# A change to a kernel

A Trainium2 kernel in Tile. Each change is traced through the code before it is run; then its result is given, and at the end why.

## The inputs

From the reference program:

~~~python
D_MODEL = 1024
BATCH = 1
SEQ = 512
DEPTH = 2
GRID_W = 64
CTX_LEN = 256
HEAD_DIM = 64
N_HEADS = D_MODEL // HEAD_DIM
HEADS_A = N_HEADS // 2
HEADS_B = N_HEADS - HEADS_A
GQA_GROUP = 4
KV_A = HEADS_A // GQA_GROUP
KV_B = HEADS_B // GQA_GROUP
WINDOW = 128
Q_BLOCK = 128
HEADS_C = D_MODEL // (2 * HEAD_DIM)
FFN_HIDDEN = ((8 * D_MODEL // 3 + 255) // 256) * 256
ROPE_THETA = 10000.0
EPS = 1e-6
NEG_INF = -1e30
N_EVEN = (DEPTH + 1) // 2
N_ODD = DEPTH // 2
EVEN_IN = (HEADS_A + 2 * KV_A + HEADS_B + 2 * KV_B) * HEAD_DIM
EVEN_OUT = (HEADS_A + HEADS_B) * HEAD_DIM
ODD_IN = 3 * 2 * HEADS_C * HEAD_DIM
ODD_OUT = HEADS_C * 2 * HEAD_DIM
kernel_name = "hybrid_dit_window_axial_diff_prefix"
_drawn_inputs = setup_inputs
def setup_inputs(seed: int = 0) -> dict:
    key = jax.random.key(seed)
    ks = jax.random.split(key, 26)
    f32 = jnp.float32
    def nrm(k, shape, s):
        return jax.random.normal(k, shape, f32) * s
    def gain(k, shape):
        return 1.0 + 0.02 * jax.random.normal(k, shape, f32)
    D, F, d = D_MODEL, FFN_HIDDEN, HEAD_DIM
    return {
        "x": nrm(ks[0], (BATCH, SEQ, D), 1.0),
        "c": nrm(ks[1], (BATCH, D), 1.0),
        "ctx": nrm(ks[2], (BATCH, CTX_LEN, D), 1.0),
        "c_ctx": nrm(ks[3], (D,), 1.0),
        "mod_w": nrm(ks[4], (DEPTH, D, 6 * D), 0.5 * D ** -0.5),
        "mod_b": nrm(ks[5], (DEPTH, 6 * D), 0.02),
        "norm_mix_w": gain(ks[6], (DEPTH, D)),
        "norm_ffn_w": gain(ks[7], (DEPTH, D)),
        "ev_w_in": nrm(ks[8], (N_EVEN, D, EVEN_IN), D ** -0.5),
        "ev_w_out": nrm(ks[9], (N_EVEN, EVEN_OUT, D), EVEN_OUT ** -0.5),
        "ev_qn_a": gain(ks[10], (N_EVEN, d)),
        "ev_kn_a": gain(ks[11], (N_EVEN, d)),
        "ev_qn_b": gain(ks[12], (N_EVEN, d)),
        "ev_kn_b": gain(ks[13], (N_EVEN, d)),
        "ev_sink_a": nrm(ks[14], (N_EVEN, HEADS_A), 0.5),
        "od_w_in": nrm(ks[15], (N_ODD, D, ODD_IN), D ** -0.5),
        "od_w_out": nrm(ks[16], (N_ODD, ODD_OUT, D), ODD_OUT ** -0.5),
        "od_qn": gain(ks[17], (N_ODD, d)),
        "od_kn": gain(ks[18], (N_ODD, d)),
        "od_lq1": nrm(ks[19], (N_ODD, d), 0.1),
        "od_lk1": nrm(ks[20], (N_ODD, d), 0.1),
        "od_lq2": nrm(ks[21], (N_ODD, d), 0.1),
        "od_lk2": nrm(ks[22], (N_ODD, d), 0.1),
        "od_subln": gain(ks[23], (N_ODD, 2 * d)),
        "ffn_w_in": nrm(ks[24], (DEPTH, D, 2 * F), D ** -0.5),
        "ffn_w_out": nrm(ks[25], (DEPTH, F, D), F ** -0.5),
    }
def setup_inputs(seed=0):
    import zlib
    import numpy as np
    out = dict(_drawn_inputs(seed))
    spreads = {}
    factors = {'norm_mix_w': 8.0,
     'norm_ffn_w': 6.625,
     'ev_qn_a': 8.0,
     'ev_kn_a': 8.0,
     'ev_qn_b': 8.0,
     'ev_kn_b': 8.0,
     'ev_sink_a': 8.0,
     'od_qn': 8.0,
     'od_kn': 8.0,
     'od_lq1': 8.0,
     'od_lk1': 8.0,
     'od_lq2': 37.516,
     'od_lk2': 8.0,
     'od_subln': 197.35}
    for name, (base, spread) in spreads.items():
        noise = np.random.default_rng([zlib.crc32(name.encode()), seed]).standard_normal(out[name].shape)
        drawn = base * np.exp(spread * noise) if base else spread * noise
        out[name] = __import__('jax').numpy.asarray(drawn.astype(out[name].dtype))
    for name, factor in factors.items():
        out[name] = (out[name] * factor).astype(out[name].dtype)
    return out
~~~

## The kernel

This version passes the check below. Parts that the changes do not touch are left out, as marked.

~~~python
import math
from contextlib import ExitStack, contextmanager
import numpy as np
import concourse.bass as bass
import concourse.tile as tile
from concourse import mybir
from concourse._compat import with_exitstack
F32 = mybir.dt.float32
F32R = mybir.dt.float32r
BF16 = mybir.dt.bfloat16
AF = mybir.ActivationFunctionType
ALU = mybir.AluOpType
AX = mybir.AxisListType
AP = bass.AP
P = 128
D = 1024
KT = D // P
SEQ = 512
CTX = 256
NT = (SEQ + CTX) // P
NTX = SEQ // P
TOK = SEQ + CTX
HD = 64
FFN = 2816
NF = FFN // P
EPS = 1e-6
NEG = -1e30
GRID_W = 64
THETA = 10000.0
CTX_FIRST = (4, 5, 0, 1, 2, 3)
WBUF = 5
PBUF = 4
MODS0 = (0, 2, 2, 0)
LAM_INIT = 0.8 - 0.6 * math.exp(-0.3)
C_ID, C_S2, C_ONE, C_S4 = 0, 128, 130, 258
C_N = C_S4 + 4
def swap_pairs(ap):
    dims = [list(d) for d in ap.ap]
    step, n = dims[-1]
    return AP(ap.tensor, ap.offset + step, dims[:-1] + [[2 * step, n // 2], [-step, 2]])
def bc(ap, pos, n):
    dims = [list(d) for d in ap.ap]
    return AP(ap.tensor, ap.offset, dims[:pos] + [[0, n]] + dims[pos:])
def dram_rows(ap, n=P):
    return AP(ap.tensor, ap.offset, [[0, n]] + [list(d) for d in ap.ap])
@with_exitstack
def backbone(es: ExitStack, tc: tile.TileContext, x, c, ctx, c_ctx, mod_w, mod_b, norm_mix_w, norm_ffn_w,
             ev_w_in, ev_w_out, ev_qn_a, ev_kn_a, ev_qn_b, ev_kn_b, ev_sink_a,
             od_w_in, od_w_out, od_qn, od_kn, od_lq1, od_lk1, od_lq2, od_lk2, od_subln,
             ffn_w_in, ffn_w_out, consts, masks, rope, out):
    nc = tc.nc
    PSUM = bass.MemoryType.PSUM
    cp = es.enter_context(tc.tile_pool(name="cp", bufs=1))
    keep = es.enter_context(tc.tile_pool(name="keep", bufs=1))
    small = es.enter_context(tc.tile_pool(name="small", bufs=6))
    dram = es.enter_context(tc.tile_pool(name="dram", bufs=1, space=bass.MemoryType.DRAM))
    p_1 = es.enter_context(tc.tile_pool(name="p_1", bufs=1, space=PSUM))
    p_sc = None
    turn = {"acc": 0, "tr": 0, "sum": 0}
    def phase_pool(name, side="left", **kw):
        return tc.tile_pool(name=name, bufs=1, side=side, reuse_waits="tile", **kw)
    class Pool:
        def __init__(self, name, side="left", **kw):
            self.cm = phase_pool(name, side, **kw)
            self.pool = self.cm.__enter__()
        def close(self):
            self.cm.__exit__(None, None, None)
    def raw_tile(shape, name):
        return keep.tile(shape, F32, name=name, tag="raw", bufs=2)
    def acc_tile(name, n=512, one=None):
        if one is None:
            one = turn["acc"] = 1 - turn["acc"]
        return p_1.tile([P, 512], F32, name=name, tag=f"acc{one}")[:, :n]
    def z_tile(name, shape):
        return acc_tile(name).rearrange("p (k c) -> p k c", c=P)
    def tr_tile(name, shape, dt=F32, one=None):
        if one is None:
            one = turn["tr"] = 1 - turn["tr"]
        return p_1.tile(shape, dt, name=name, tag=f"tr{one}")
    @contextmanager
    def behind(*names):
        with ExitStack() as st:
            for name in names:
                if name in turn:
                    st.enter_context(tc.issue_after(turn[name].ins))
            yield
# ... lines 87 to 129 left out
    def mod_steps(l, part, n, new_tile, pool, bank, wide=None, room=("modr", 1)):
# ... lines 131 to 135 left out
        for pc in range(pieces):
            w = new_tile([P, kp, width], "modw")
# ... lines 138 to 146 left out
        yield
# ... lines 148 to 153 left out
    def mod_chunk(*args, **kw):
        for _ in mod_steps(*args, **kw):
            pass
    def mod_stream(groups, pool, bank):
# ... lines 158 to 163 left out
        def load(g, c, pc):
# ... lines 165 to 168 left out
            raws.append((g, c, pc, w))
        def products(g, c, pc, w):
            streams = c[3]
            if not pc:
                accs[c] = [pool.tile([P, width], F32, name="ma", tag="ma", bufs=6) for _ in range(streams)]
# ... lines 174 to 191 left out
            if pc and c == g[-1]:
                full.append(g)
        def sums(g):
            every = [acc for c in g for acc in accs.pop(c)]
# ... lines 196 to 202 left out
            yield
# ... lines 204 to 211 left out
        while pieces or raws or full or rows:
            if rows:
                for _ in rows.pop():
                    pass
            if full:
                rows.append(sums(full.pop()))
                next(rows[0])
            if len(raws) == 2 or not pieces and raws:
                with behind("evac"):
                    products(*raws.pop(0))
            if pieces:
                load(*pieces.pop(0))
            yield
# ... lines 225 to 258 left out
    def norm_steps(t, xt, l, f, pool, tags=(("nh", 2), ("nhc", 2)), room=None, bank=tr_tile, to=None, pool_scale=False):
# ... lines 260 to 262 left out
        halves = hc if isinstance(hc, list) else [hc[:, 0:4], hc[:, 4:8]]
# ... lines 264 to 271 left out
        yield
# ... lines 273 to 287 left out
    def norm_hT(*args, **kw):
        with tc.high_priority(300):
            for _ in norm_steps(*args, **kw):
                pass
    def unit(pool, views, shape, bufs, name, sub=None, new_tile=raw_tile):
        raw = new_tile(shape, name + "r")
        for dst, src in views(raw):
            turn["load"] = nc.sync.dma_start(dst, src)
        p_hi, p_lo = pool if isinstance(pool, tuple) else (pool, pool)
        hi = p_hi.tile(shape, F32R, name=name + "h", tag="whi", bufs=bufs)
        lo = p_lo.tile(shape, F32R, name=name + "l", tag="wlo", bufs=bufs)
        with behind("pool_scale"):
            nc.scalar.copy(hi, raw)
            (sub or nc.vector).tensor_sub(lo, raw, f32(hi))
        return hi, lo
# ... lines 303 to 310 left out
        w = pool.tile([P, 2, HD], F32, name="rw", tag="rw")
# ... lines 312 to 324 left out
        nc.sync.dma_start(rp, rope)
        n = nq + nk
        w = pool.tile([P, 2, 2, HD], F32, name="rw", tag="rw")
        nc.sync.dma_start(w[:, 0, 0, :], dram_rows(wq))
        nc.sync.dma_start(w[:, 0, 1, :], dram_rows(wk))
        nc.vector.tensor_scalar(w[:, 0, 0, :], w[:, 0, 0, :], HD ** -0.5, None, ALU.mult)
        for j in range(2):
            nc.vector.tensor_copy(w[:, 1, j, :].rearrange("p (a b) -> p a b", b=2), swap_pairs(w[:, 0, j, :]))
        tb = pool.tile([P, NTX, 2, n, HD], F32, name="rt", tag="rt")
        wc = pool.tile([P, n, HD], F32, name="rc", tag="rc")
        for j, h0, m in ((0, 0, nq), (1, nq, nk)):
            nc.vector.tensor_copy(wc[:, h0:h0 + m], bc(w[:, 0, j, :], 1, m))
            for i in range(2):
                wj = bc(bc(w[:, i, j, :], 1, m), 1, NTX)
                nc.vector.tensor_tensor(tb[:, :, i, h0:h0 + m], bc(rp[:, :, i, :], 2, m), wj, ALU.mult)
        return wc, tb
    def rotate_all(raw, h0, n, t, wc, tb, pool):
        sq = pool.tile([P, n * HD], F32, name="sq", tag="qz", bufs=2)
        nc.scalar.activation(sq, raw, AF.Square)
        ss = small.tile([P, n], F32, name="qss", tag="qss")
        nc.vector.tensor_reduce(ss, sq.rearrange("p (h d) -> p h d", d=HD), AX.X, ALU.add)
        r = rsqrt(ss, n, 1.0 / HD, "q")
        y = pool.tile([P, n, HD], F32, name="qy", tag="qy", bufs=2)
        rh = raw.rearrange("p (h d) -> p h d", d=HD)
        if t >= NTX:
            nc.vector.tensor_tensor(y, rh, wc[:, h0:h0 + n], ALU.mult)
            return y, r
        z = pool.tile([P, n, HD], F32, name="qz", tag="qz", bufs=2)
        nc.vector.tensor_tensor(z.rearrange("p h (a b) -> p (h a) b", b=2),
                                swap_pairs(raw), tb[:, t, 1].rearrange("p h (a b) -> p (h a) b", b=2), ALU.mult)
        nc.vector.tensor_tensor(y, rh, tb[:, t, 0], ALU.mult)
        nc.vector.tensor_add(y, y, z)
        return y, r
    def rotate(raw, nq, nk, t, w, tb, pool):
        n = nq + nk
        sq = pool.tile([P, n * HD], F32, name="sq", tag="qz", bufs=2)
        nc.scalar.activation(sq, raw, AF.Square)
        ss = small.tile([P, n], F32, name="qss", tag="qss")
        nc.vector.tensor_reduce(ss, sq.rearrange("p (h d) -> p h d", d=HD), AX.X, ALU.add)
        r = rsqrt(ss, n, 1.0 / HD, "q")
        y = pool.tile([P, n, HD], F32, name="qy", tag="qy", bufs=2)
        rh = raw.rearrange("p (h d) -> p h d", d=HD)
        parts = [p for p in ((0, 0, nq), (1, nq, nk)) if p[2]]
        if t >= NTX:
            for j, h0, m in parts:
                nc.vector.tensor_tensor(y[:, h0:h0 + m], rh[:, h0:h0 + m], bc(w[:, j, :], 1, m), ALU.mult)
            return y, r
        z = pool.tile([P, n, HD], F32, name="qz", tag="qz", bufs=2)
        for j, h0, m in parts:
            sn = tb[:, j, t, 1, :].rearrange("p (a b) -> p a b", b=2)
            nc.vector.tensor_tensor(z[:, h0:h0 + m].rearrange("p h (a b) -> p h a b", b=2),
                                    swap_pairs(rh[:, h0:h0 + m]), bc(sn, 1, m), ALU.mult)
            nc.vector.tensor_tensor(y[:, h0:h0 + m], rh[:, h0:h0 + m], bc(tb[:, j, t, 0, :], 1, m), ALU.mult)
        nc.vector.tensor_add(y, y, z)
        return y, r
    def project(ps, t, ws, c0, c1, ks=range(KT)):
        hs = [tile_T(j, t) for j in range(2)]
        for k in ks:
            whi, wlo = ws[k // 2]
            a, b = whi[:, k % 2, c0:c1], wlo[:, k % 2, c0:c1]
            nc.tensor.matmul(ps, hs[0][:, k, :], a, start=k == 0, stop=False)
            nc.tensor.matmul(ps, hs[0][:, k, :], b, start=False, stop=False)
            nc.tensor.matmul(ps, hs[1][:, k, :], a, start=False, stop=k == KT - 1)
    def residual(xt, ps, g, n, pool=None, eng=nc.vector, rb=2):
        tmp = ps if pool is None else pool.tile([P, 512], F32, name="rtmp", tag="rtmp", bufs=rb)
        nc.vector.tensor_mul(tmp, ps, g[:, n * 512:(n + 1) * 512])
        eng.tensor_add(xt[:, n * 512:(n + 1) * 512], xt[:, n * 512:(n + 1) * 512], tmp)
    def split(pool, src, shape, tag, bufs):
        hi = pool.tile(shape, F32R, name=tag + "h", tag=tag + "h", bufs=bufs)
        lo = pool.tile(shape, F32R, name=tag + "l", tag=tag + "l", bufs=bufs)
        turn[tag] = nc.scalar.copy(hi, src), nc.vector.tensor_sub(lo, src, f32(hi))
        return hi, lo
# ... lines 397 to 413 stand in the diff
        qs = {}
        yield qs, kT, vv
        for t in CTX_FIRST:
            ps = acc_tile("inps", 384, one=0) if b or t in CTX_FIRST[-2:] else p_sc.pool.tile([P, 1024], F32, name="inps", tag="sc", bufs=2)[:, :384]
            project(ps, t, ws, 0, 384, range(4))
            yield
            project(ps, t, ws, 0, 384, range(4, KT))
            raw = wp.tile([P, 384], F32, name="qkv", tag="qkv", bufs=2)
            nc.scalar.copy(raw, ps)
            nc.gpsimd.tensor_copy(vv[:, t, :], raw[:, 320:384])
            y, r = rotate(raw[:, 0:320], 4, 1, t, wc, tb, wp)
            nc.gpsimd.tensor_tensor(y, y, bc(r, 2, HD), ALU.mult)
            qd = wp.tile([P, 4, 2, HD], F32R, name="qd", tag="qd", bufs=2)
            nc.scalar.copy(qd[:, :, 0, :], y[:, 0:4])
            nc.vector.tensor_sub(qd[:, :, 1, :], y[:, 0:4], f32(qd[:, :, 0, :]))
            kd = wp.tile([P, 2, 2, HD], F32R, name="kd", tag="kd", bufs=2)
            kb = bc(y[:, 4, :], 1, 2)
            nc.scalar.copy(kd[:, 0], kb)
            nc.gpsimd.tensor_sub(kd[:, 1], kb, f32(kd[:, 0]))
            def turn_q(t=t, qd=qd):
# ... lines 434 to 440 stand in the diff
                pk = tr_tile("kpt", [P, 2, P], F32R)
                for j in range(2):
                    nc.tensor.transpose(pk[:, j, :], kd[:, j].rearrange("p a d -> p (a d)"), identr)
                nc.scalar.copy(kT[:, :, t * P:(t + 1) * P], f32(pk))
            later += [turn_q, turn_k]
            yield
    def attend0(b, t, state, o_t, sink, negsink, mp):
        qs, kT, vv = state
        isA = b < 2
        if t >= NTX:
            xt0, nx = 0, 0
        elif isA:
            xt0 = max(t - 1, 0)
            nx = min(t + 2, NTX) - xt0
        else:
            xt0, nx = 0, NTX
        n = CTX + nx * P
        k0, k1 = xt0 * P, (xt0 + nx) * P
        vt = [4, 5] + list(range(xt0, xt0 + nx))
        masks = []
        if isA and nx and t > 0:
            masks.append((t - 1 - xt0, 0))
        if isA and nx and t < NTX - 1:
            masks.append((t + 1 - xt0, 1))
        P4 = mp.tile([P, 4, TOK], F32, name="Pt", tag="Pt", bufs=2)
        Pt = [P4[:, h, :] for h in range(4)]
        for hp in range(2):
            nm = small.tile([P, 2], F32, name="nm", tag="nm")
            sm = small.tile([P, 2], F32, name="sm", tag="sm")
            hs = 4 * b + 2 * hp
            for hh in range(2):
                sc = p_sc.pool.tile([P, 1024], F32, name="sc", tag="sc", bufs=2)
                q = qs[t][:, 2 * hp + hh, :]
                for s0, c0, c1, last in ((256, SEQ, TOK, True), (512, k0, k1, not masks))[:2 if nx else 1]:
                    for j in range(2):
                        nc.tensor.matmul(sc[:, s0:s0 + c1 - c0], q, kT[:, j, c0:c1], start=j == 0, stop=bool(j and last))
                for a, (kk, mk) in enumerate(masks):
                    nc.tensor.matmul(sc[:, 512 + kk * P:512 + (kk + 1) * P], identb, maskb[:, mk, :],
                                     start=False, stop=a == len(masks) - 1)
                p = Pt[2 * hp + hh]
                s = sc[:, 256:256 + n]
                c1 = slice(hh, hh + 1)
                if isA:
                    mx = small.tile([P, 1], F32, name="mx", tag="mx")
                    nc.vector.tensor_reduce(mx, s, AX.X, ALU.max)
                    nc.vector.scalar_tensor_tensor(nm[:, c1], mx, -1.0, negsink[:, hs + hh:hs + hh + 1],
                                                   ALU.mult, ALU.min)
                else:
                    nc.vector.tensor_reduce(nm[:, c1], s, AX.X, ALU.max, negate=True)
                turn["exp"] = nc.scalar.activation(p[:, :n], s, AF.Exp, bias=nm[:, c1], accum_out=sm[:, c1])
                if not hh:
                    yield
            if isA:
                es_ = small.tile([P, 2], F32, name="es", tag="es")
                nc.gpsimd.tensor_add(es_, nm, sink[:, hs:hs + 2])
                nc.scalar.activation(es_, es_, AF.Exp)
                nc.vector.tensor_add(sm, sm, es_)
            rc = small.tile([P, 2], F32, name="rc", tag="rc")
            nc.vector.reciprocal(rc, sm)
            for hh in range(2):
                p = Pt[2 * hp + hh]
                nc.gpsimd.tensor_scalar(p[:, :n], p[:, :n], rc[:, hh:hh + 1], 1.0, ALU.mult, ALU.mult)
            yield
        av = acc_tile("av", 256, one=1)
        nk = n // P
        for kc in range(nk):
            pt = tr_tile("ppt", [P, 4, P], one=kc % 2)
            cs = slice(kc * P, (kc + 1) * P)
            for h in range(4):
                nc.tensor.transpose(pt[:, h, :], Pt[h][:, cs], ident)
            if kc % 2:
                nc.vector.tensor_copy(P4[:, :, cs], pt)
            else:
                nc.scalar.copy(P4[:, :, cs], pt)
            if kc % 2 or kc == nk - 1:
                yield kc == nk - 1
# ... lines 517 to 538 left out
    def weight1(h, u, wh, sub):
        def views(raw):
            for j in range(3):
                yield raw[:, :, j * P:(j + 1) * P], od_w_in[
                    0, u * 256:(u + 1) * 256, j * D + h * P:j * D + (h + 1) * P].rearrange("(j p) n -> p j n", p=P)
        return unit(wh, views, [P, 2, 384], WBUF, "wi", sub)
    class Proj1:
        def __init__(self, h, ws, tabs, wp, st, qp):
            self.h, self.ws, self.wp, self.qp = h, ws, wp, qp
            self.wc, self.tb = tabs
            self.kT = st.tile([P, 2, TOK], F32R, name="kT", tag="kT")
            self.vv = st.tile([P, NT, P], F32, name="vv", tag="vv")
# ... lines 551 to 553 left out
        def sums(self, t, ps, ks):
            project(ps[:, :self.width(t)], t, self.ws, 384 - self.width(t), 384, ks)
        def finish(self, t, ps):
            n, wp, kT, qs = self.width(t), self.wp.pool, self.kT, self.qs
            m, h0 = (n - P) // HD, 0 if t < NTX else 2
            raw = wp.tile([P, 384], F32, name="qkv", tag="qkv", bufs=4)
            nc.scalar.copy(raw[:, :n], ps[:, :n])
            nc.gpsimd.tensor_copy(self.vv[:, t, :], raw[:, n - P:n])
            y, r = rotate_all(raw[:, :n - P], h0, m, t, self.wc, self.tb, wp)
            nc.gpsimd.tensor_tensor(y, y, bc(r, 2, HD), ALU.mult)
            nq = m - 2
            if nq:
                qd = wp.tile([P, 2, 2, 2, HD], F32R, name="qd", tag="qd", bufs=3)
# ... lines 567 to 569 left out
            kd = wp.tile([P, 2, 2, HD], F32R, name="kd", tag="kd", bufs=3)
            nc.scalar.copy(kd[:, :, 0, :], y[:, nq:nq + 2])
            nc.gpsimd.tensor_sub(kd[:, :, 1, :], y[:, nq:nq + 2], f32(kd[:, :, 0, :]))
            def transposes():
                if nq:
# ... lines 575 to 578 left out
                    qt = self.qp.tile([P, 2, 2, P], F32R, name="qt", tag="qt", bufs=5)
                    nc.scalar.copy(qt, f32(pt))
                    qs[t] = qt
# ... lines 582 to 586 left out
    def attend1(h, t, state, o_t, nlam, subln, mp):
# ... lines 588 to 591 left out
        for a in range(2):
# ... lines 593 to 600 left out
            turn["exp"] = nc.scalar.activation(e, s, AF.Exp, bias=mx[:, a:a + 1], accum_out=sm[:, a:a + 1])
            E.append(e)
# ... lines 603 to 607 left out
        yield
# ... lines 609 to 620 left out
        yield
        av = acc_tile("av", P, one=1)
        for kc, PT in enumerate(pts):
            nc.tensor.matmul(av, PT, vv[:, vt[kc], :], start=kc == 0, stop=kc == NT - 1)
# ... lines 625 to 631 left out
    def out_units(wp, w_out, subs=(nc.gpsimd,), rooms=(raw_tile,)):
        for k in range(KT):
            def views(raw, k=k):
                yield raw, w_out[0, k * P:(k + 1) * P, :]
            yield unit(wp, views, [P, D], 8, "wo", subs[k % len(subs)], rooms[k % len(rooms)])
    class OutProj:
        def __init__(self, l, ws, o_t, xs, pool):
            self.l, self.ws, self.o_t, self.xs, self.g = l, ws, o_t, xs, {}
# ... lines 640 to 656 left out
        def sums(self, t, bank=None, pool=None, add=nc.vector, ns=range(2)):
            ohi, olo = tile_T(0, t), tile_T(1, t)
            for n in ns:
                ps = acc_tile("ops", one=bank)
                for k in range(KT):
                    a, b = (z[:, n * 512:(n + 1) * 512] for z in self.ws[k])
# ... lines 663 to 666 left out
    PRODUCTS = {"P1": ("G1", "B11", 0), "P2": ("G2", "B21", 2), "P3": ("S4", "B22", 1), "P4": ("U2", "T4", 0),
# ... lines 668 to 678 left out
        for th, after in (("1", (last_norm, differences)), ("2", (None, last_difference))):
# ... lines 680 to 682 left out
    def raw_quarters():
        wide = []
        def first_raw(name):
            i = QUARTERS.index(name) % 2
            if not i:
                wide.append(raw_tile([P, 2, 4, P], "wr"))
            return wide[-1][:, i]
        return first_raw
    def gate_up_blocks(l, N, H, order, first_raw, next_raw, ring, ahead, early, tmp, deep, hid, singles, z, after, done=None):
        raw, sums, ops, psum, tmps = {}, {}, {}, {}, {}
# ... lines 693 to 697 left out
        need = list(dict.fromkeys((f, uses(f, p)) for f, p in steps))
        loaded = 0
        lows = set()
        def load(f):
            nonlocal loaded
            while loaded <= min(f, NF - 1):
# ... lines 704 to 710 left out
        def source(n):
# ... lines 712 to 720 left out
            else:
                w = tr_tile("ws", [P, 4, P])
# ... lines 723 to 749 left out
        def product(f, p):
# ... lines 751 to 755 left out
            else:
                _, b, i = PRODUCTS[p]
# ... lines 758 to 774 left out
            elif p == "P5":
                copied("s5")
            elif p == "P6":
                copied("s2")
            elif p in ("P2", "P3"):
# ... lines 780 to 783 left out
            elif p == "P7":
                tmps[f, "c2"] = bank(f, 0)[:, N:2 * N] if N <= 256 else small_tile()
                nc.vector.tensor_add(tmps[f, "c2"], ps, tmps[f, "s5"])
            elif p == "P4":
# ... lines 788 to 793 left out
            elif p[:2] == "G2":
                tmps[f, "sg"] = small_tile()
                nc.scalar.activation(tmps[f, "sg"], ps, AF.Silu)
            elif p[:2] == "U2":
# ... lines 798 to 802 left out
        while n < len(QUARTERS) + 2:
            with behind(*((after,) if n >= len(early) else ())):
                operand(n)
            n += 1
        for s in order:
# ... lines 808 to 811 left out
            for _ in range(2 if i > 2 else 0):
# ... lines 813 to 815 left out
                elif n == len(early) + ahead:
# ... lines 817 to 823 left out
        held = 2
        g = [gate_row(0, 5, i, pool) for i in range(2)]
        for p, tiles in enumerate(((4, 5, 0), (1, 2, 3))):
# ... lines 827 to 865 left out
    def way_out1(xs, hidr, pool, places_w, places_h):
# ... lines 867 to 869 left out
        held = 4
        ready = {}
        def ready_hid(f):
            def views(raw):
                yield raw, ffn_w_out[1, f * P:(f + 1) * P, :]
# ... lines 875 to 880 left out
            else:
                w = [z.rearrange("p (k c) -> p k c", k=4) for z in unit(pool, views, [P, D], 5, "wd")]
# ... lines 883 to 895 left out
            for i in range(len(places)):
                sums(f, i)
        for f in range(NF - held, NF):
            ready_hid(f)
        for i, (t, n) in enumerate(places):
            for f in range(NF - held, NF):
                sums(f, i)
            residual(xs[t], banks[i], g, n)
            nc.sync.dma_start(out[0, t * P:(t + 1) * P, n * 512:(n + 1) * 512], xs[t][:, n * 512:(n + 1) * 512])
    class Pairs:
        def __init__(self):
            self.new = self.last = None
        def push(self, gen):
            self.flush()
            self.new, self.last = gen, self.new
            next(gen)
            if self.last:
                next(self.last)
        def step(self):
            next(self.new)
            self.flush()
        def flush(self):
            for _ in self.last or ():
                pass
            self.last = None
        def end(self):
            self.flush()
            for _ in self.new:
                pass
    class Staggered:
        def __init__(self):
            self.last = ()
        def push(self, gen):
            next(gen)
            self.flush()
            self.last = gen
        def flush(self):
            for _ in self.last:
                pass
            self.last = ()
    def start_tile(shape, name):
        return start.pool.tile(shape, F32, name=name, tag="mw", bufs=6)
    def start_mod(n):
        for part in range(2):
            mod_chunk(0, part, n, raw_tile if n == 3 and part == 0 else start_tile, start.pool, f"acc{part}", p_sc)
    p_sc = Pool("p_sc0", space=PSUM)
    wp = Pool("mw0", "right")
    xs = {t: load_x(t) for t in CTX_FIRST[:2]}
    start_mod(0)
    start_mod(1)
    xs.update({t: load_x(t) for t in CTX_FIRST[2:]})
    xT = start.pool.tile([P, KT, TOK], F32, name="xT")
    for t in CTX_FIRST:
        h = start.pool.tile([P, D], F32, name="nh", tag="nh", bufs=2)
        ss = small.tile([P, 1], F32, name="nss", tag="nss")
        nc.scalar.activation(h, xs[t], AF.Square, accum_out=ss)
        nc.vector.tensor_scalar(h, xs[t], rsqrt(ss, 1, 1.0 / D, "n"), None, ALU.mult)
        for g in range(2):
            pt = tr_tile("npt", [P, 4, P])
            for k in range(4):
                nc.tensor.transpose(pt[:, k, :], h[:, (4 * g + k) * P:(4 * g + k + 1) * P], ident)
            nc.scalar.copy(xT[:, 4 * g:4 * g + 4, t * P:(t + 1) * P], pt)
    start_mod(2)
    start_mod(3)
    for k in range(KT):
        for i, (s0, s1) in ((1, (SEQ, TOK)), (0, (0, SEQ))):
            nc.vector.tensor_scalar(xT[:, k, s0:s1], xT[:, k, s0:s1], aff[0][:, 0, k, i:i + 1],
                                    modc[0][:, 0, k, i:i + 1], ALU.mult, ALU.add)
        for s0, s1, ks in ((SEQ, TOK, slice(k - 1, k + 1)), (0, SEQ, slice(k, k + 1))):
            if s0 == 0 or k % 2:
                hi, lo = (cols_T(j, s0, s1)[:, ks, :] for j in range(2))
# ... lines 967 to 973 stand in the diff
    at = Pool("mix0")
    sink = at.pool.tile([P, 8], F32, name="sink")
    nc.sync.dma_start(sink, dram_rows(ev_sink_a[0]))
    negsink = at.pool.tile([P, 8], F32, name="negsink")
# ... lines 978 to 990 stand in the diff
    def scores0(i):
        if i not in attend:
            b, t = steps[i]
            attend[i] = attend0(b, t, state, o_t, sink, negsink, at.pool)
        next(attend[i])
    turned_all = set()
    def transposes0(i):
        if i in attend and i not in turned_all:
            if next(attend[i]):
                turned_all.add(i)
# ... lines 1001 to 1011 stand in the diff
                mod_runs.append(mod_steps(*mods.pop(0), raw_tile, at.pool, "acc0"))
                next(mod_runs[-1])
    def mod_ends():
# ... lines 1015 to 1066 stand in the diff
                if b == 1 and j == NT - 1:
                    mod_ends()
                    for k in range(2):
                        gate_mem(0, 2, k)
                if j == NT - 1:
                    state = nxt
                continue
            if t == 0:
                transposes0(i - 1)
                scores0(i)
                scores0(i)
                transposes0(i - 1)
                mod_ends()
                mod_run(1)
                scores0(i)
                transposes0(i - 1)
                scores0(i)
                values0(i - 1)
                mod_ends()
                wp.close()
                even.close()
# ... lines 1088 to 1107 stand in the diff
                room = [z[:, 0] for z in ctx_room([P, 1, KT, P], F32, "nroom")]
            if t > 2:
                oproj.sums(t - 3, 0, ns=range(1, 2))
            if t > 3:
                for _ in norm_steps(t - 4, xs[t - 4], 0, 1, None, room=room):
                    pass
            values0(i - 1)
            if t == NT - 1:
                open_ctx()
            oproj.operand(t - 1)
        i = len(steps) - 1
        transposes0(i)
        oproj.sums(3, 0, ns=range(1))
        transposes0(i)
        transposes0(i)
        values0(i)
        oproj.operand(NT - 1)
        odd.close()
        at.close()
        half = TOK // 2
        nh_tiles = half // P
        blk = Pool("blk0")
        rawh = Pool("rawh0")
        b2 = [[blk.pool.tile([P, 4, half], F32R, name=f"b{kh + 1}2{j}") for j in range(2)] for kh in range(2)]
        rh = [rawh.pool.tile([P, 4, half], F32, name=f"rawh{kh}") for kh in range(2)]
        wide = rawh.pool.tile([P, 4 * half], F32, name="nhs")
        with behind("exp"):
            nc.scalar.activation(small.tile([P, 1], F32, name="nss", tag="nss"), neghalf[:, 0:1], AF.Silu)
        norms = {}
        def norm0(t):
            h = wide[:, :D].rearrange("p (k c) -> p k c", c=P)
            c0 = (t if t >= nh_tiles else NT - 1) * P - half
            to = {"to": lambda j, g: b2[g][j][:, :, c0:c0 + P]} if t >= nh_tiles else {}
            norms[t] = norm_steps(t, xs[t], 0, 1, None, room=(h, [z[:, :, c0:c0 + P] for z in rh]),
                                  bank=tr_tile if t < NT - 1 else z_tile, **to)
            with tc.high_priority(300):
                if t < NT - 1:
                    for _ in norms[t]:
                        pass
                else:
                    next(norms[t])
        oproj.sums(3, 1, ns=range(1, 2))
        norm0(2)
        oproj.sums(4, 0, ns=range(1))
        oproj.sums(4, 1, ns=range(1, 2))
        norm0(3)
        oproj.sums(5, 0, ns=range(1))
        norm0(4)
        oproj.sums(5, 1, ns=range(1, 2))
        norm0(5)
    opa.close()
    wp.close()
    p_sc.close()
    singles = Pool("singles0", space=PSUM)
    blkt = Pool("blkt0", "right")
    ring = Pool("ring0", "right")
    tmp = Pool("tmp0", "right")
    t13 = [[blkt.pool.tile([P, 4, half], F32R, name=f"t{i}{j}") for j in range(2)] for i in (1, 3)]
    rows4 = [z.rearrange("p k c -> p (k c)") for z in ctx_room([P, KT, TOK - SEQ], F32R, "hTt")]
    t2 = [z[:, :4 * half].rearrange("p (k c) -> p k c", c=half) for z in rows4]
    H = {f"B{kh + 1}1": [hT[j][0][:, 4 * kh:4 * kh + 4, 0:half] for j in range(2)] for kh in range(2)}
    H |= {"B12": b2[0], "B22": b2[1], "T1": t13[0], "T2": t2, "T3": t13[1], "T4": b2[0]}
    mods0 = []
    def last_norm():
        with tc.high_priority(300):
            for _ in norms[NT - 1]:
                pass
    def differences():
        t1 = wide.rearrange("p (k c) -> p k c", c=half)
        (h11, l11), (b12, b22) = (f32(z) for z in H["B11"]), rh
        with tc.high_priority(300):
            nc.vector.tensor_sub(t1, b12, h11)
            nc.gpsimd.tensor_sub(b12, b22, b12)
            nc.vector.tensor_sub(t1, t1, l11)
            split_into(H["T1"], t1)
            nc.vector.tensor_sub(b22, b22, t1)
            split_into(H["T2"], b22)
            split_into(H["T3"], b12)
    def last_difference():
# ... lines 1187 to 1193 left out
        mods0.append(Pool("mods0"))
# ... lines 1195 to 1199 left out
    def hid_store(f, th):
        nc.sync.dma_start(hidm[f][:, th * half:(th + 1) * half], stage.pop((f, th)))
# ... lines 1202 to 1205 left out
    groups.append([(1, 2, n, 1) for n in range(4)])
    streams = {}
    def mod_hook():
        if not streams:
            streams[0] = mod_stream(groups, mods0[0].pool, lambda: "acc1")
        if next(streams[0], True):
            if gates:
                gate_mem(*gates.pop(0), "acc1")
# ... lines 1214 to 1216 left out
    if True:
# ... lines 1218 to 1231 left out
        def finish_norm(t):
            def call():
                with tc.high_priority(300):
                    for _ in late_norms[t]:
                        pass
            return call
        def done0(t, n):
# ... lines 1239 to 1242 left out
            if t in (4, 5, 0):
                late_norms[t] = norm_steps(t, xs[t], 1, 0, out0.pool, (("nh", 2), ("nhc", 1)))
                with tc.high_priority(300):
                    next(late_norms[t])
# ... lines 1247 to 1252 left out
        def mod_hook1(p, f):
            turn["pass"] = p
            if f % 10 < 9 if p == 0 else f > 7:
                next(streams[1], None)
        ws1 = []
        def small_loads():
            ws1.append(lambda_rows(cp))
        def early_weight(u):
            return lambda: ws1.append(weight1(0, u, (whi.pool, wlo.pool), nc.gpsimd))
        hooks = {(1, 0): [open_ctx], (1, 3): [finish_norm(4)], (1, 5): [finish_norm(5)], (1, 7): [finish_norm(0)],
                 (1, 8): [small_loads], (1, 10): [lambda: ws1.append(head_tables(wt.pool, od_qn[0], od_kn[0], 2, 2))]}
# ... lines 1264 to 1269 left out
    wp = Pool("mw1", "right")
    wh = (whi.pool, wlo.pool)
    lqk, tabs = ws1[:2]
    del ws1[:2]
    fp.close()
    at = Pool("mix1")
# ... lines 1276 to 1279 left out
    def new_head(ws):
        h = len(state)
        state.append(Proj1(h, ws, tabs, wp, states[(7 - h) % 3].pool, at.pool))
    def halves():
        for h in range(1, 8):
            new_head([weight1(h, u, wh, nc.gpsimd) for u in range(4)])
            for t in CTX_FIRST:
                ps = acc_tile("inps", one=0)
                state[h].sums(t, ps, range(4))
                yield t
                state[h].sums(t, ps, range(4, KT))
                late.append((count + 5, state[h].finish(t, ps)))
                yield t
    todo = halves()
    def step():
        nonlocal count
        t = next(todo, None)
        count += 1
        return t
    def turned(always=False):
        if late and (always or late[0][0] <= count):
            late.pop(0)[1]()
    def last_norm0(t):
        h, hc = (raw_tile([P, KT, P], "nhc") if t == 2 and i else keep.tile([P, KT, P], F32, name="nh", tag="xo", bufs=6)
                 for i in range(2))
        with tc.high_priority(300):
            for _ in norm_steps(t, xs[t], 1, 0, None, room=(h, hc), pool_scale=True):
                pass
    if True:
# ... lines 1309 to 1314 left out
        def ready(t):
            late.append((0, first.finish(t, banks[t])))
# ... lines 1317 to 1336 left out
        with behind("load"):
# ... lines 1338 to 1345 left out
        def scores(i):
            h, t = divmod(i, NTX)
            attend[i] = attend1(h, t, state[h], o_t, nlam, subln, at.pool)
            next(attend[i])
        def transposed(i):
            next(attend[i])
        def values(i):
            if i in attend:
                for _ in attend.pop(i):
# ... lines 1355 to 1371 left out
        while late:
            turned(True)
        wp.close()
# ... lines 1375 to 1378 left out
        wp = Pool("w1", "right")
        scores(last + 1)
        units = out_units(wp.pool, od_w_out, (nc.gpsimd, nc.vector), (raw_tile, raw_tile, lambda shape, name:
                       wp.pool.tile(shape, F32, name=name, tag="wor", bufs=1)))
        ws = list(units)
# ... lines 1384 to 1388 left out
        oproj = OutProj(1, ws, o_t, xs, opa.pool)
# ... lines 1390 to 1408 left out
        def slot(name, pool, shape=(P, 4, SEQ), dtype=F32):
            return pool.pool.tile(list(shape), dtype, name=name, tag="hid", bufs=3)
        with behind("exp"):
# ... lines 1412 to 1415 left out
        def normed(t, stop=None):
# ... lines 1417 to 1419 left out
            with tc.high_priority(300):
                if stop:
                    next(norms[t])
                else:
                    for _ in norms[t]:
# ... lines 1425 to 1435 left out
    wp.close()
# ... lines 1437 to 1439 left out
    first.append(slot("first1", high, (P, 4, 4, P), F32R))
# ... lines 1441 to 1483 left out
    manual.__exit__(None, None, None)
# ... lines 1485 to 1512 left out
_INS = ["x", "c", "ctx", "c_ctx", "mod_w", "mod_b", "norm_mix_w", "norm_ffn_w",
        "ev_w_in", "ev_w_out", "ev_qn_a", "ev_kn_a", "ev_qn_b", "ev_kn_b", "ev_sink_a",
# ... lines 1515 to 1517 left out
def kernel(**inputs):
    import concourse.bacc as _bacc
    import concourse.tile as _tile
    from concourse import mybir as _mybir
    from concourse.bass_utils import run_bass_kernel_spmd as _run
# ... lines 1523 to 1525 left out
    for name in _INS:
        a = np.ascontiguousarray(inputs[name])
        arrays[f"in_{name}_dram"] = a
        args.append(nc.dram_tensor(f"in_{name}_dram", a.shape, _mybir.dt.from_np(a.dtype), kind="ExternalInput").ap())
    for i, (shape, dtype) in enumerate(_OUTS):
        dt = _mybir.dt.from_np(np.dtype(dtype))
        args.append(nc.dram_tensor(f"out_{i}_dram", shape, dt, kind="ExternalOutput").ap())
# ... lines 1533 to 1537 left out
~~~

## The check

Each version is built for the chip and then run in the instruction-level simulator with its race detector on. The run must end, and the outputs must be finite and agree with the reference within bounds. A version can fail by a data race, a semaphore race, a deadlock, NaN or inf, wrong values, a read of memory that it has not written, or a refusal by the build. The simulator fills memory that was never written with NaN and refuses most reads of bytes that still belong to an earlier tile. Tile gives a tile its slot at its first write; tiles of one tag take their slots in the order in which the code first writes them, while other ready work may be reordered; a deadlock over slots is found when the kernel is built.

## Change 1, to the kernel above

~~~diff
--- before.py
+++ after.py
@@ -397,17 +397,15 @@
     def weights0(b, wp, subs, new_tile=raw_tile):
         qc, kc, vc = ((b * 256, 512 + 64 * b, 640 + 64 * b) if b < 2 else
                       (768 + (b - 2) * 256, 1280 + 64 * (b - 2), 1408 + 64 * (b - 2)))
-        ws = []
         for u in range(4):
             def views(raw, u=u):
                 for c0, c1, s in ((0, 256, qc), (256, 320, kc), (320, 384, vc)):
                     yield raw[:, :, c0:c1], ev_w_in[0, u * 256:(u + 1) * 256, s:s + c1 - c0].rearrange(
                         "(j p) n -> p j n", p=P)
-            ws.append(unit(wp, views, [P, 2, 384], WBUF, "wi", subs[u % len(subs)], new_tile))
-        return ws
+            yield unit(wp, views, [P, 2, 384], WBUF + 1, "wi", subs[u % len(subs)], new_tile)
     def tables0(j, tabs, wp):
         tabs[j] = rope_tables(wp, *((ev_qn_a[0], ev_kn_a[0]) if j == 0 else (ev_qn_b[0], ev_kn_b[0])))
-    def in_proj0(b, ws, tabs, wp, st, qp, later):
+    def in_proj0(b, ws, tabs, wp, st, later):
         wc, tb = tabs[b // 2]
         kT = st.tile([P, 2, TOK], F32R, name="kT", tag="kT")
         vv = st.tile([P, NT, HD], F32, name="vv", tag="vv")
@@ -434,7 +432,7 @@
                 pt = tr_tile("qpt", [P, 4, P], F32R)
                 for h in range(4):
                     nc.tensor.transpose(pt[:, h, :], qd[:, h].rearrange("p a d -> p (a d)"), identr)
-                qt = qp.tile([P, 4, P], F32R, name="qt", tag="qt", bufs=6)
+                qt = st.tile([P, 4, P], F32R, name="qt", tag="qt", bufs=6)
                 nc.scalar.copy(qt, f32(pt))
                 qs[t] = qt
             def turn_k(t=t, kd=kd):
@@ -967,7 +965,7 @@
                 nc.scalar.copy(hi, xT[:, ks, s0:s1])
                 (nc.gpsimd if s0 else nc.vector).tensor_sub(lo, xT[:, ks, s0:s1], f32(hi))
     mods = [(0, part, n) for part in (2, 3, 4) for n in range(4)]
-    ws = weights0(0, wp.pool, (nc.vector,), start_tile)
+    ws = list(weights0(0, wp.pool, (nc.vector,), start_tile))
     tabs = {}
     tables0(0, tabs, wp.pool)
     start.close()
@@ -978,13 +976,24 @@
     nc.vector.tensor_scalar(negsink, sink, -1.0, None, ALU.mult)
     odd = Pool("odd0")
     even = Pool("even0")
-    due = []
-    proj = in_proj0(0, ws, tabs, wp.pool, even.pool, wp.pool, due)
+    manual = tc.manual_schedule(engines={mybir.EngineType.PE})
+    manual.__enter__()
+    due, made = [], 0
+    proj = in_proj0(0, ws, tabs, wp.pool, even.pool, due)
     state = next(proj)
-    for _ in range(2 * NT - 4):
-        next(proj)
+    def half0(n=1):
+        nonlocal made
+        for _ in range(n):
+            while made % 2 and len(due) > 2:
+                due.pop(0)()
+            next(proj)
+            made += 1
+    def turned0():
         if len(due) > 2:
             due.pop(0)()
+    for _ in range(2 * NT - 4):
+        half0()
+        turned0()
     o_t = [keep.tile([P, KT, P], F32, name=f"o{t}", tag="xo", bufs=6) for t in range(NT)]
     steps = [(b, t) for b in range(4) for t in (CTX_FIRST if b < 3 else range(NT))]
     attend, mod_runs = {}, []
@@ -1001,11 +1010,6 @@
     def values0(i):
         for _ in attend.pop(i, ()):
             pass
-    def half0(n):
-        for _ in range(n):
-            if len(due) > 2:
-                due.pop(0)()
-            next(proj, None)
     def mod_run(n):
         for _ in range(n):
             if mods:
@@ -1015,52 +1019,37 @@
         while mod_runs:
             for _ in mod_runs.pop(0):
                 pass
-    manual = tc.manual_schedule(engines={mybir.EngineType.PE})
-    manual.__enter__()
-    HALVES = ((2, 2, 2, 4, 2, 4), (2, 2, 2, 2, 2, 2), (2, 2, 4, 2, 2, 0))
+    HALVES = ((2, 2, 3, 3, 3, 3), (2, 2, 2, 2, 2, 2), (2, 2, 2, 3, 2, 1))
     RUNS = ((0, 0, 1, 1, 1, 0), (0, 1, 1, 1, 1, 1), (0, 0, 0, 1, 1, 1))
+    units = weights0(1, wp.pool, (nc.gpsimd, nc.vector))
+    ws = [next(units) for _ in range(2)]
     if True:
         for i, (b, t) in enumerate(steps):
             j = i % NT
-            if j == 0 and b < 3:
+            if j == (0 if b else 2) and b < 3:
                 if b == 1:
                     tables0(1, tabs, wp.pool)
-                ws = weights0(b + 1, wp.pool, (nc.gpsimd, nc.vector))
-            if i == 0:
-                for n in range(2):
-                    scores0(i)
-                    scores0(i)
-                    half0(1)
-            if j == (0 if b else 2) and b < 3:
-                proj = in_proj0(b + 1, ws, tabs, wp.pool, (even if b % 2 else odd).pool,
-                                (wp if b % 2 else odd).pool, due)
+                ws += units
+                proj = in_proj0(b + 1, ws, tabs, wp.pool, (even if b % 2 else odd).pool, due)
                 nxt = next(proj)
+            if j == 4 and b < 2:
+                units = weights0(b + 2, wp.pool, (nc.gpsimd, nc.vector))
+                ws = [next(units) for _ in range(2)]
             if b < 3:
                 n = HALVES[b][j]
-                if j:
-                    scores0(i)
-                    mod_ends()
-                    scores0(i)
-                    half0((n + 1) // 2)
-                    transposes0(i - 1)
-                    scores0(i)
-                    transposes0(i - 1)
-                    scores0(i)
-                    transposes0(i - 1)
-                    half0(n // 2)
-                    values0(i - 1)
-                elif i:
-                    scores0(i)
-                    mod_ends()
-                    scores0(i)
-                    transposes0(i - 1)
-                    scores0(i)
-                    transposes0(i - 1)
-                    scores0(i)
-                    half0(n // 2)
-                    transposes0(i - 1)
-                    values0(i - 1)
-                    half0(n // 2)
+                scores0(i)
+                mod_ends()
+                scores0(i)
+                half0((n + 1) // 2)
+                transposes0(i - 1)
+                scores0(i)
+                transposes0(i - 1)
+                scores0(i)
+                transposes0(i - 1)
+                half0(n // 2)
+                turned0()
+                values0(i - 1)
+                turned0()
                 mod_run(RUNS[b][j])
                 while b == 2 and j == NT - 1 and due:
                     due.pop(0)()
@@ -1088,20 +1077,27 @@
                 wp = Pool("w0", "right")
                 opa = Pool("opa", "right")
                 xs = [None] * NT
-                units = out_units(wp.pool, ev_w_out, (nc.gpsimd, nc.vector))
+                units = out_units(wp.pool, ev_w_out, (nc.vector,))
                 ws = [next(units) for _ in range(2)]
                 oproj = OutProj(0, ws, o_t, xs, opa.pool)
                 continue
+            scores0(i)
             if t < 3:
                 with behind("exp"):
-                    ws += [next(units) for _ in range(3)]
-            scores0(i)
+                    ws.append(next(units))
             scores0(i)
             if t > 2:
+                with behind("exp"):
+                    ws += units
                 oproj.sums(t - 3, 0, ns=range(1))
             transposes0(i - 1)
-            scores0(i)
+            if t > 2:
+                scores0(i)
             transposes0(i - 1)
+            if t < 3:
+                scores0(i)
+                with behind("exp"):
+                    ws.append(next(units))
             scores0(i)
             transposes0(i - 1)
             if t == 4:
~~~

### Trace

1. The diff, in order.
 - `weights0` becomes a generator. The `whi`/`wlo` rings go from 5 to 6 slots, each [P,2,384] fp32 = 3072 B per partition.
 - `in_proj0` loses `qp`. Tag `qt` (6 × 2048 B) moves into `st`.
 - The first weights are wrapped in `list(...)`.
 - `manual_schedule` for PE now opens before the first projection.
 - `half0` now pops `due` before second halves and calls `next(proj)` with no default. `turned0` is new.
 - `HALVES` becomes ((2,2,3,3,3,3),(2,2,2,2,2,2),(2,2,2,3,2,1)). `RUNS` is unchanged.
 - Two weight units are fetched early. The j == 0 special case is removed.
 - In b = 3, `units` uses only `nc.vector` and its loads are spread over the steps.

2. Does `next(proj)` raise StopIteration? The generator yields twice per tile, so 12 halves. Projection 0 gets 8 before the steps, then 2 + 2. Projection 1 gets 3·4 = 12, projection 2 gets 12, and projection 3 gets 2+2+2+3+2+1 = 12. Each count is exact, so none is exhausted early.

3. Weight ring of 6.
 - Group 0 holds slots 0-3. Group 1's first two units take 4 and 5. Its last two, at i = 2, take 0 and 1, after `made` = 12 has issued every product of group 0.
 - Group 2 takes 2, 3 at i = 4 and 4, 5 at i = 6, when `made` = 24 and group 1 is finished.
 - Group 3 takes 0, 1 at i = 10 and 2, 3 at i = 12, when `made` = 36.
 - `ws += units` extends the list before `in_proj0` receives it, and the later `ws = [...]` rebinds a new list. No PE product waits for a slot held by a product behind it.

4. Are `qs` and `kT` filled before the scores read them?
 - After the first 8 halves `due` holds k0, q1, k1, so q4, k4, q5, k5, q0 are done.
 - i = 0 (t = 4) reads q4 and the context keys. Its second half pops k0, and the two `turned0` calls pop q1 and k1.
 - i = 1 ends by popping q2 and k2. i = 2 (t = 0) reads keys 0-1, which are present, and ends by popping q3 and k3.
 - i = 3 reads keys 0-2 and i = 4 reads keys 1-3, all written by then.
 - At i = 6, t = 4 of group 1 reads q4 and context keys, popped at i = 3 and 4. k3 of group 1 is popped at the end of i = 6, before i = 10 needs it. These orders hold.

5. Removed j == 0 case. At i = 6 the second half (`made` = 25) first writes the new `vv` of projection 2 through `nc.gpsimd.tensor_copy(vv[:, t, :], ...)`. The old `vv` in `even` is read only later, by `values0(5)`. Is that a cycle? On PE, between that half and the `av` products, stands only `turn_q` of the previous projection, whose `qd` was written earlier. The `av` products need P4, whose transposes and copies are already traced. Nothing there needs the new `vv`, so GpSimd merely waits for them. The new `kT` is written after `values0(5)`, and the old one's scores are all traced by i = 5. At i = 12 the same holds for `odd`. No cycle here.

6. Moved `qt`. Projections 0 and 2 use `even`, 1 and 3 use `odd`. Reuse in projection 2 comes when group 0's scores are finished. `even.close()` in b = 3 leaves group 3's tiles in `odd`. `wp` loses 12 KiB and gains 6 KiB, while `even` gains 12 KiB. The net is 6 KiB more per partition. The full total cannot be formed because pool contents are left out.

7. Bank `acc0`. `p_1` has `bufs=1`, so tag `acc0` is one slot. For b ≥ 1, `ps = acc_tile("inps", 384, one=0)` takes it at the first half (`project(..., range(4))`, then `yield`). It is released only after `nc.scalar.copy(raw, ps)`, which follows the second half. Who else takes `acc0` in between? `mod_run` makes `mod_steps(*mods.pop(0), raw_tile, at.pool, "acc0")`.

8. Parity of `made` where `mod_run` stands:
 - End of i = 0: 10, RUNS 0. End of i = 1: 12, RUNS 0.
 - i = 2: `half0((3 + 1) // 2)` = 2 halves gives 14, then `half0(3 // 2)` = 1 half gives 15. The last is the first half of tile 5 of projection 1, so `inps` sits half summed in `acc0`. RUNS[0][2] = 1, so `mod_run(1)` starts a modulation step.
 - i = 3: `scores0`, then `mod_ends()` exhausts that generator, then `scores0`, and only then `half0(2)` with the missing second half.
 The old first row (2,2,2,4,2,4) was even everywhere, so each pair was closed before `mod_run`, and `mod_ends` preceded the next first half.

9. Can the order be relaxed? PE is under `manual_schedule`, so its products stay in code order: first half into `acc0`, modulation product into `acc0`, second half. The modulation tile's first write waits for `inps` to be released. That release needs `raw`, which needs the second half, which stands behind the modulation product on PE. The Trainium skill's TensorE page says matmuls start and complete in program order; only weight loads move ahead. This is a closed cycle.

10. Does it depend on unseen lines? The body of `mod_steps` is left out, so its write to the bank is not printed. Its last positional argument is a PSUM tag, and `start_mod` likewise passes `f"acc{part}"`. A contraction over D's partitions landing in a PSUM bank is PE work. On whichever side of its `yield` the write lies, it is traced between the two halves. The same clash recurs at i = 4 (`made` = 21, RUNS 1) and in b = 2 at j = 3 and j = 4.

11. The b = 3 changes. `units` yields 8 in all: 2 at t = 0, two for each of t = 1 and t = 2, and the rest at t = 3 before `oproj.sums(0, ...)`. All eight exist before the first sum, in a ring of 8. That closes.

12. Weighing. Value order, weight slots and key order hold. The 6 KiB of growth is an open risk of refusal. The single-slot `acc0` cycle at i = 2 to 3 does not depend on timing. The forecast is a deadlock over slots found at build time, with the unseen `mod_steps` body as the main doubt.

Verdict before the run: it deadlocks (chance of passing: 27 in 100).

### Result

The version deadlocked.

~~~text
DeadlockException: Deadlock detected!
Tile rw_1813 (needed by I-1814, InstDMACopy from kernel.py::312) is waiting for a slot of tag 'rw' (without tag= or offset=, a tile's tag is its name) of pool 'mw0' (bufs=1); all of that tag's slots are held by rw_474.
Tile modw_1368 (needed by I-1369, InstDMACopy from kernel.py::138) is waiting for a slot of tag 'raw' of pool 'keep' (bufs=2); all of that tag's slots are held by modw_1147, modw_1153.
Tile mod_1146 (needed by I-1149, InstMatmult from kernel.py::143) is waiting for a slot of tag 'acc0' of pool 'p_1' (bufs=1); all of that tag's slots are held by inps_1117.
If the tiles on a line above must be live at the same time, raise bufs= for their tag or give some of them another tag.
  line 1529, in kernel: with _tile.TileContext(nc, schedule_with_timeline_sim=True) as tc:
~~~

## Trying a fix

Steps 7 to 9 found this fault: in the third message line `mod_1146` waits in `acc0` for `inps_1117`. The `raw` and `rw` lines likely follow from it. A repair must make `made` even before every `mod_run(1)`, in `HALVES[0]` and `HALVES[2]`.

~~~diff
--- before.py
+++ after.py
@@ -1020,5 +1020,5 @@
             for _ in mod_runs.pop(0):
                 pass
-    HALVES = ((2, 2, 3, 3, 3, 3), (2, 2, 2, 2, 2, 2), (2, 2, 2, 3, 2, 1))
+    HALVES = ((2, 2, 2, 4, 2, 4), (2, 2, 2, 2, 2, 2), (2, 2, 2, 2, 2, 2))
     RUNS = ((0, 0, 1, 1, 1, 0), (0, 1, 1, 1, 1, 1), (0, 0, 0, 1, 1, 1))
     units = weights0(1, wp.pool, (nc.gpsimd, nc.vector))
~~~

Every entry is even and each projection still gets 12 halves, so `inps` is evacuated before a modulation tile takes `acc0`. Group weights still finish at `made` = 12, 24, 36 and 48, which keeps the six-slot ring sound. Projection 3 now ends in the second half of i = 17, but all of `due` is popped before b = 3. The 6 KiB of growth and some unseen slot order remain as risks; a pass is likelier than not. Chance of passing: 77 in 100.

The patched version passed the check.

The run confirms that even counts before each modulation run remove the deadlock, and that the 6 KiB of growth fits; the patched version was not run on a chip. The patch cures the fault. It gives up the spread of halves over b = 0: the old first row is back, and projection 3 gets two halves in its last step. The other parts of the change stay. No run tested either row alone. The "must" before the run is too strong: an even `made` is one way to break the wait, and a modulation tile that does not take the slot held by `inps` would not wait for it either; no run tried that. That the `raw` and `rw` lines follow was only said as likely.

## Why change 1 failed

No other work may start on a tag that has one slot while a half-summed tile holds it, if both are written on an engine kept in code order and the half that frees the tile is still to come. The rule comes from the code, the message and the run. Before the change each entry of `HALVES` was even, so each pair was closed before `mod_run`.

On a chip. The build stops while the instructions are being ordered, so no program exists and nothing reaches a chip.

The trace in hindsight. The forecast was right. Step 8 decided it, with steps 7 and 9. The recurrences that step 10 gives recount correctly: `made` is 21 at i = 4, and 45 and 47 in b = 2 at j = 3 and 4.

Step 4 is false in one place: "popped at i = 3 and 4". All of q4, k4, q5 and k5 of projection 1 are popped at i = 3: two inside `half0`, at `made` = 17, and two by `turned0`. Its conclusion holds.

Step 10 rested on the left-out body of `mod_steps`; the message settles it by naming I-1149, a matmul that needs `mod_1146`. The doubt about space in step 6 is settled by the patched version: it leaves the pools and rings of the change as they are, and it was built and passed.

To carry over. When a change alters how many half-steps run in an iteration, or where other work stands among them, check at each point where other work is started whether a half-finished accumulation still holds a single-slot PSUM tag that this work also takes on an engine kept in code order.
